# A change to a kernel

A Trainium2 kernel in raw Bass. Each change is traced through the code before it is run; then its result is given, and at the end why.

## The inputs

From the reference program:

~~~python
D_MODEL = 1024
BATCH = 1
SEQ = 2048
DEPTH = 1
DEC_BATCH = 8
DEC_SEQ = 1
PAST_LEN = 4096
PAGE_SIZE = 128
N_META = 16
D_MIX = D_MODEL
D_ATT = D_MIX // 2
D_RNN = D_MIX - D_ATT
HEAD_DIM = 64
N_ATT_HEADS = D_ATT // HEAD_DIM
N_RNN_BLOCKS = 8
RNN_BLOCK = D_RNN // N_RNN_BLOCKS
RNN_CONV = 4
RG_C = 8.0
D_FF = 11 * D_MODEL // 4
FFN_CONV = 3
Q_BLOCK = 128
EPS = 1e-6
ATT_SCALE = HEAD_DIM ** -0.5
FORGET_BIAS_LO = 2.0
FORGET_BIAS_HI = 6.0
D_IN = 3 * D_ATT + N_ATT_HEADS + 2 * D_RNN
SPLIT_IDX = (D_ATT, 2 * D_ATT, 3 * D_ATT, 3 * D_ATT + N_ATT_HEADS, 3 * D_ATT + N_ATT_HEADS + D_RNN)
kernel_name = 'fox_rglru_hymba_decode_step'
~~~

The reference program's inputs, by name, type and shape:

~~~text
x_prompt: float32 [1, 2048, 1024]
x_sample: float32 [8, 1, 1024]
cache_k: float32 [1, 320, 128, 8, 64]
cache_v: float32 [1, 320, 128, 8, 64]
cache_logf: float32 [1, 320, 128, 8]
state_rnn_h: float32 [1, 8, 512]
state_rnn_conv: float32 [1, 8, 3, 512]
state_ffn_conv: float32 [1, 8, 2, 2816]
page_table: int32 [8, 32]
meta_tokens: float32 [16, 1024]
norm_mix: float32 [1, 1024]
w_in: float32 [1, 1024, 2568]
b_forget: float32 [1, 8]
rnn_conv_w: float32 [1, 4, 512]
rnn_conv_b: float32 [1, 512]
w_rg_a: float32 [1, 8, 64, 64]
b_rg_a: float32 [1, 512]
w_rg_x: float32 [1, 8, 64, 64]
b_rg_x: float32 [1, 512]
rg_lambda: float32 [1, 512]
norm_att_out: float32 [1, 512]
norm_rnn_out: float32 [1, 512]
w_out: float32 [1, 1024, 1024]
norm_ffn: float32 [1, 1024]
w_ffn_up: float32 [1, 1024, 5632]
ffn_conv_w: float32 [1, 3, 2816]
ffn_conv_b: float32 [1, 2816]
w_ffn_down: float32 [1, 2816, 1024]
norm_final: float32 [1024]
~~~

## The kernel

This version passes the check below. Parts that the changes do not touch are left out, as marked.

~~~python
from contextlib import ExitStack
import numpy as np
import concourse.bass as bass
from concourse import mybir
F32 = mybir.dt.float32
F32R = mybir.dt.float32r
BF16 = mybir.dt.bfloat16
I32 = mybir.dt.int32
ALU = mybir.AluOpType
ACT = mybir.ActivationFunctionType
AX = mybir.AxisListType
P = 128
# ... lines 13 to 16 left out
NH = 8
# ... lines 18 to 31 left out
NS = 8
# ... lines 33 to 42 left out
NPG = NS * PAGES
# ... lines 44 to 51 left out
def inner_landed(f):
    return 16 * (f // NGR) + 16 + (32 * 4 * NS + 16 if f % NGR >= 3 else 0)
# ... lines 54 to 62 left out
        self.at, self.per, self.base = self.base + self.k, per, self.base + self.k + i * per
# ... lines 64 to 161 left out
def build(nc, a, out):
    ctx = ExitStack()
    with ctx:
# ... lines 165 to 177 left out
        mixT = dram("mixT", (DM, TP))
        x2T = dram("x2T", (DM, TP))
        gT = dram("gT", (DFF, TP))
        qrow = dram("qrow", (NS, DATT))
# ... lines 182 to 188 left out
        prior = sb("prior", [P, P], F32)
# ... lines 190 to 192 left out
        rstate = sb("rstate", [P, 4, 3, NS], F32)
# ... lines 194 to 240 left out
        cb = sb("cb", [P, NS, 1 + PAGES, NH], F32, m2)
        od = sb("od", [P, DATT], F32, m2)
        cnew = sb("cnew", [P, NS, NH], F32, m2)
# ... lines 244 to 281 left out
        fstate = sb("fstate", [P, FC, 2, NS], F32, m3)
# ... lines 283 to 316 left out
        over = sb("over", [P, 6 * KC * P + 4 * P + FC * 4 + FC * 2 * NS + TP + TP + 2 + TP + 2 + 4 * BW + 2 * P - 6 * BW - 2 * FH * P
# ... lines 318 to 367 left out
        phase_end = sem("phase_end")
# ... lines 369 to 377 left out
        va_ld = [sem("va_ld0"), sem("va_ld1")]
# ... lines 379 to 382 left out
        nt = sem("nt")
        na = sem("na")
        sT = sem("sT")
        ex = sem("ex")
        pv = sem("pv")
        dec = x_pad
        rd = sem("rd")
        rd_ld = sem("rd_ld")
        on = sem("on")
        ao_st = [sem("ao_st0"), sem("ao_st1")]
# ... lines 393 to 396 left out
        kpp = sem("kpp")
        kd = sem("kd")
        kf = sem("kf")
        mr = sem("mr")
        de = sem("de")
        dn = sem("dn")
        vd = sem("vd")
        df = sem("df")
        od_s = sem("od_s")
        av = sem("av")
        at_s = sem("at_s")
# ... lines 408 to 420 left out
        mix_at = [32 * 4 * NS + 16] * 8 + [24 * NH + 16, 24 * NH + 32]
# ... lines 422 to 456 left out
        def _(e):
            for s in (*x_st, *t_st, *z_st, r_st, r_gate, r_act, r_y, t_pe, t_ev, pv, kf, df, vd, mr, *ao_st, od_s,
                      at_s, *tt_st, tt_ev, *go_st, gcv, tt_pe, y_tp, y_tk):
# ... lines 460 to 473 left out
            e.dma_start(xin[NMETA:NMETA + NS, 0], a["x_sample"][:, 0, :]).then_inc(x_last, 16)
# ... lines 475 to 509 left out
            def fetch_keys(s, g):
                e.wait_ge(kpp, 16 * s + g - 3)
                e.sem_inc(go, 1)
                fetch_pages("cache_k", Kpg, kg_ld, s, g)
            def fetch_cached_values(s, g):
                e.wait_ge(vd, 16 * s + g + 1)
                e.sem_inc(go, 1)
                fetch_pages("cache_v", Vpg, vg_ld, s, g)
            def sync_head(i, u, order, more):
                for what, n in order:
                    if what == "k" and n < 8 + 8 * min(more, 1) + 8 * (more > 1) and more:
                        fetch_keys(i + 1 + n // 16, n % 16)
                    if what == "v" and n < (20 if more else 16):
                        fetch_cached_values(i + n // 16, n % 16)
                    if what == "values" and more:
                        e.wait_ge(pv, 51 * i + 1)
                        e.sem_inc(go, 1)
                        fetch_values(i + 1, 1 - u)
                    if what == "head" and more > 1:
                        e.wait_ge(prep, 7 * i + 14)
                        e.sem_inc(go, 1)
                        e.wait_ge(dec, i + 3)
                        e.sem_inc(go, 1)
                        fetch_head(i + 2)
                    if what == "query" and more > 1:
                        e.wait_ge(kf, 4 * i + 5)
                        e.sem_inc(go, 1)
                        fetch_query(i + 2, u)
            for st in z_st:
                e.wait_ge(st, 128 + 32 + 1)
            e.wait_ge(f_st, 80)
            e.wait_ge(g_mm, 5 * (NIN - 1))
            e.dma_start(K0[0:HD], kT[0:HD, :]).then_inc(st_ld, 16)
            e.dma_start(K0[HD:P], kT[0:HD, :]).then_inc(st_ld, 16)
            e.dma_start(pgid[:], a["page_table"]).then_inc(pg_ld, 16)
            e.dma_start(pgcol[:], a["page_column"]).then_inc(pg_ld, 16)
            e.wait_ge(r_sc, 4)
            e.dma_start(Qst[0:HD], qT[0:HD, :]).then_inc(st_ld, 16)
            e.dma_start(Qst[HD:P], qT[0:HD, :]).then_inc(st_ld, 16)
            e.wait_ge(r_y, 5)
            e.dma_start(mixT[DM - P:DM, :], RX[:, 3:3 + TP]).then_inc(r_st, 16)
            e.wait_ge(c_att2, 1)
            e.dma_start(Kst2[HD + 2:HD + 4], decayT[:, 0, :]).then_inc(x_first, 16)
            e.wait_ge(pg_ld, 32)
            def fetch_first_keys(g):
                if g >= 4:
                    e.wait_ge(kpp, g - 3)
                fetch_pages("cache_k", Kpg, kg_ld, 0, g)
            e.wait_ge(g_mm, 5 * NIN)
            for g in range(2):
                fetch_first_keys(g)
            e.wait_ge(t_ev, 49)
            e.wait_ge(t_pe, 53)
            fetch_query(0, 0)
            for g in range(2, 4):
                fetch_first_keys(g)
            e.wait_ge(phase_end, 4)
            e.dma_start(cnew[:].rearrange("p s h -> p (s h)"),
                        out["logf_sample"][0, :, 0].rearrange("s h -> (s h)").partition_broadcast(P)).then_inc(lf_ld, 16)
            e.wait_ge(c_att, 1)
            fetch_values(0, 0)
            e.sem_inc(vd, 3)
            for g in range(4, 8):
                fetch_first_keys(g)
            e.wait_ge(prep, 7)
            e.wait_ge(dec, 2)
            e.wait_ge(c_att2, 4)
            fetch_head(1)
            for g in range(8, PAGES // 2):
                fetch_first_keys(g)
                if g == 8:
                    fetch_query(1, 1)
            e.wait_ge(lf_tp, 16)
            e.wait_ge(c_att, 2)
            for g in range(4):
                fetch_cached_values(0, g)
            for g in range(4):
                fetch_keys(1, g)
            sync_head(0, 0, load_order(True, False), 2)
            for ii in range(2):
                for v in range(2):
                    sync_head(2 * ii + 1 + v, 1 - v, load_order(False, False), 2)
# ... lines 592 to 598 stand in the diff
            def fetch_norm(n):
                src = mixT.rearrange("(k p) n -> p k n", p=P)
                if n == 9:
                    e.dma_start(MF[:, 0:4, 9 * HB:TPR], src[:, 0:4, 9 * HB:TPR]).then_inc(mix_ld[n], 16)
                    e.dma_start(MF[:, 4:8, 9 * HB:TP], src[:, 4:8, 9 * HB:TP]).then_inc(mix_ld[n], 16)
                else:
                    e.dma_start(MF[:, :, cols(n, HB)], src[:, :, cols(n, HB)]).then_inc(mix_ld[n], 16)
            def fetch_x2_rows(n, half):
                b, s = n - 10, n % NRS
                src = x2T.rearrange("(k p) n -> p k n", p=P)
                if half == 0 and n >= 10 + NRS:
                    if (n - NRS) % 2 == 0:
                        e.wait_ge(nst, 10 + (n - NRS - 10) // 2 + 1)
                    else:
                        e.wait_ge(nlo, 10 + (n - NRS - 11) // 2 + 1)
                e.wait_ge(xs_st[b // 2], 16 * (4 * half + 4))
                e.dma_start(NR[:, s, 4 * half:4 * half + 4], src[:, 4 * half:4 * half + 4, cols(b, HB)])\
                    .then_inc(nr_ld[s], 16)
            def fetch_first_residual(k):
                m, j, s = k % 2, k // 2, k % NB
                if k >= NB:
                    e.wait_ge(xs_st[s], 16)
                    e.wait_ge(x2_acc, NT + k - NB + 1)
                e.dma_start(XS[:, s], xT[m * P:(m + 1) * P, cols(j)]).then_inc(xs_ld[s], 16)
            def fetch_residual(m):
                for j in range(NB):
                    e.wait_ge(xs_st[j], 16 * m)
                    e.wait_ge(x2_acc, NT + 5 * (m - 1) + j + 1)
                    e.dma_start(XS[:, j], xT[m * P:(m + 1) * P, cols(j)]).then_inc(xs_ld[j], 16)
            fetch_norm(0)
            fetch_v(0, 0)
            fetch_norm(1)
            fetch_norm(2)
            fetch_v(1, 1)
            for n in range(3, 5):
                fetch_norm(n)
            for k in range(NB):
                fetch_first_residual(k)
            for n in range(5, 10):
                fetch_norm(n)
            for k in range(5, 7):
                fetch_first_residual(k)
            e.wait_ge(v_lo, 1)
            fetch_v(2, 0)
            e.wait_ge(v_lo, 2)
            fetch_v(3, 1)
            for k in range(7, 10):
                fetch_first_residual(k)
            e.dma_start(ftab[:], a["ffn_table"]).then_inc(c_ld, 16)
            e.dma_start(fstate[:], a["ffn_state"]).then_inc(c_ld, 16)
            for m in range(2, 8):
                fetch_residual(m)
                e.wait_ge(v_lo, m + 1)
                fetch_v(m + 2, m % 2)
                if m == 5:
                    for n in range(10, 10 + NRS):
                        fetch_x2_rows(n, 0)
            for n in range(10, 20):
                if n >= 10 + NRS:
                    fetch_x2_rows(n, 0)
                fetch_x2_rows(n, 1)
            with e.Fori(1, FC) as f:
                for u in range(2):
                    e.wait_ge(v_lo, 2 * f + 7 + u)
                    e.dma_start(VR[:, u], a["w_up"][f, u]).then_inc(v_ld[u], 16)
            e.wait_ge(v_lo, 52)
            e.wait_ge(u_mm, 5 * 51)
            def fetch_down(n, oc, h):
                if not (isinstance(n, int) and n < 2):
                    e.wait_ge(d_lo, n - 1)
                e.dma_start(DR[:, h], a["w_down"][oc, h]).then_inc(dr_ld[h], 16)
            def fetch_inner(j, q):
                f = FH * j + q
                if j == 0:
                    for st in go_st:
                        e.wait_ge(st, 16 * NB * (q + 1) + 1)
                if f >= NGR:
                    e.wait_ge(gg_lo, f - NGR + 1)
                e.dma_start(GR[f % NGR], gT[2 * q * P:(2 * q + 2) * P, cols(j)].rearrange("(k p) n -> p k n", p=P))\
                    .then_inc(gr_ld[f % NGR], 16)
            def fetch_x2(n, oc, j, v):
                if not (isinstance(n, int) and n < 2):
                    e.wait_ge(y_tp, n)
                e.dma_start(YX[:, v], x2T[bass.ds(oc * P, P), cols(j)]).then_inc(yx_ld[v], 16)
            fetch_inner(0, 0)
            fetch_down(0, 0, 0)
            for q in range(1, 3):
                fetch_inner(0, q)
            e.wait_ge(u_mm, 5 * 52)
            fetch_inner(0, 3)
            fetch_down(1, 0, 1)
            for q in range(4, NGR):
                fetch_inner(0, q)
            for j in range(NB):
                def sync_pair(i, last=False, fills=((), (), (), ())):
                    n, oc = 16 * j + 4 * i, 2 * i
                    ahead = not (last and j == NB - 1)
                    for c in range(4):
                        if c < 2:
                            fetch_down(n + c + 2, oc + 1, c)
                        elif ahead:
                            fetch_down(n + c + 2, 0 if last else oc + 2, c - 2)
                        if c == 1:
                            fetch_x2(8 * j + oc + 1, oc + 1, j, 1)
                        if c == 3 and ahead:
                            fetch_x2(8 * j + oc + 2, 0 if last else oc + 2, j + 1 if last else j, 0)
                        if j < NB - 1:
                            for q in fills[c]:
                                fetch_inner(j + 1, q)
                if j == 0:
                    fetch_down(2, 1, 0)
                    fetch_inner(0, 7)
                    fetch_x2(0, 0, 0, 0)
                    fetch_inner(0, 8)
                    fetch_down(3, 1, 1)
                    for q in range(9, FH):
                        fetch_inner(0, q)
                    fetch_x2(1, 1, 0, 1)
                    e.dma_start(gfin[:], a["norm_final"][0].partition_broadcast(P)).then_inc(nf_ld, 16)
                    fetch_down(4, 2, 0)
                    fetch_down(5, 2, 1)
                    fetch_x2(2, 2, 0, 0)
# ... lines 721 to 727 left out
        def _(e):
# ... lines 729 to 773 left out
            e.sem_inc(phase_end, 1)
# ... lines 775 to 808 left out
            def pool_products(s, v, first, last):
                for g in range(first, last):
# ... lines 811 to 813 left out
                    if done > 3:
                        e.wait_ge(kd, done - 3)
                    if done:
                        e.wait_ge(kpp, done)
                    e.sem_inc(go, 1)
                    e.tensor_tensor(prod[:, g % 4], Kpg[:, g % 4], qb[:, v].unsqueeze(1).to_broadcast([P, 2, DATT]),
                                    ALU.mult).then_inc(kpp, 1)
            pool_products(0, 0, 0, 2)
            e.wait_ge(kpp, 2)
            e.wait_ge(phase_end, 4)
# ... lines 824 to 833 left out
            e.wait_ge(kpp, 4)
# ... lines 835 to 838 left out
            e.wait_ge(kpp, 8)
# ... lines 840 to 842 left out
            e.wait_ge(kpp, 16)
# ... lines 844 to 858 left out
            def pool_head(i, v, more=True):
                e.wait_ge(pv, 51 * i + 1)
                e.wait_ge(kpp, 16 * i + 20)
# ... lines 862 to 864 left out
                e.wait_ge(kpp, 16 * i + 26)
# ... lines 866 to 875 left out
            e.wait_ge(kpp, 16 * NS)
            e.wait_ge(prep, 7 * NH)
            e.sem_inc(phase_end, 1)
            e.wait_ge(phase_end, 8)
# ... lines 880 to 963 left out
        def _(e):
# ... lines 965 to 1001 left out
            e.dma_start(rh0[:, :, 0:NS], a["rnn_h"]).then_inc(c_ld, 16)
# ... lines 1003 to 1011 left out
            def store_pair(c, forget=False):
                for j in range(NB):
# ... lines 1014 to 1017 left out
                    if forget and j == 2:
# ... lines 1019 to 1021 left out
                        e.dma_start(out["logf_sample"][0, :, 0, :], FL[NMETA:NMETA + NS, 16]).then_inc(f_st, 16)
# ... lines 1023 to 1025 left out
                e.dma_start(out["rnn_conv_sample"][0][:, 2, bass.ds(c * P, P)],
                            TS[NMETA:NMETA + NS, 0, 0]).then_inc(t_st[0], 16)
# ... lines 1028 to 1043 left out
            def take_rows(ev, slot, stored, j, kv, c):
# ... lines 1045 to 1055 left out
                if j == NB - 1:
                    e.dma_start(one_k[kv][:, f], TS[NMETA:NMETA + NS, slot, 3]).then_inc(t_st[slot], 16)
            def take_states(ev, slot, stored, c):
# ... lines 1059 to 1064 left out
                e.dma_start(out["rnn_h_sample"][0][:, f], TS[1:1 + NS, slot, 0]).then_inc(t_st[slot], 16)
            for i in range(2):
# ... lines 1067 to 1072 left out
                for u in range(2):
# ... lines 1074 to 1090 left out
                    e.dma_start(qrow[:, bass.ds(c * P, P)], TS[NMETA:NMETA + NS, slot, 0]).then_inc(t_st[slot], 16)
# ... lines 1092 to 1133 left out
            e.sem_inc(phase_end, 1)
            e.wait_ge(phase_end, 4)
            e.sem_inc(ex, 4)
# ... lines 1137 to 1139 left out
                    e.activation(xtp[:, 512 * b:512 * b + 512], PS[:, b, :], ACT.Copy).then_inc(lf_ev, 1)
                for b in range(2):
                    e.wait_ge(lf_tp, 8 * g + b + 3)
                    e.activation(earlier[:, 512 * b:512 * b + 512], PS[:, 4 + b, :], ACT.Copy).then_inc(lf_ev, 1)
                for b in range(2):
                    e.wait_ge(lf_tp, 8 * g + b + 5)
                    e.activation(earlT[:, 512 * b:512 * b + 512], PS[:, 6 + b, :], ACT.Copy).then_inc(lf_ev, 1)
                for b in range(2):
                    e.wait_ge(lf_tp, 8 * g + b + 7)
                    e.activation(cwith[:, 4 * b:4 * b + 4, 4 * g:4 * g + 4],
                                 PS[:, 4 + b, :].rearrange("p (h s g) -> p h s g", h=4, g=PAGES), ACT.Copy).then_inc(lf_ev, 1)
            def sample_exp(s, v):
                e.wait_ge(kf, 4 * s + 5)
                e.sem_inc(go, 1)
                e.activation(sc[:, v], sc[:, v], ACT.Exp).then_inc(de, 1)
            def maxima_row(i, v, g):
                w = min(512, TP - 512 * g)
                e.wait_ge(nt, 5 * i + g + 1)
                e.activation(QA[HD:HD + 2, v, 512 * g:512 * g + w], PS[HD:HD + 2, 3 - g % 2, 0:w], ACT.Copy)\
                    .then_inc(na, 1)
            for g in range(NB):
                maxima_row(0, 0, g)
            def evict(i, u, j):
                w = BW if j < NB - 1 else LASTP
                e.wait_ge(pv, 51 * i + ENDS[j] + 2)
                if j == 0:
                    e.wait_ge(ao_st[u], 8 * (i - u) + 1)
                e.activation(AO[0:HD + 1, u, j * BW:j * BW + w], PS[0:HD + 1, 4 + (u + j) % 2, 0:w], ACT.Copy)\
                    .then_inc(on, 1)
            def row_out(i, u, blocks):
                e.wait_ge(on, 5 * i + blocks + 5)
                w = min(blocks * BW, TPR)
                rows = w // (DEN_W if blocks == NB else 26)
                e.dma_start(RD[0:rows, 0, 0:w // rows], AO[HD:HD + 1, u, 0:w].rearrange("o (p n) -> o p n", p=rows))\
                    .then_inc(rd_ld, 16)
            def turned_out(i, blocks):
                e.wait_ge(rd, 3 * i + 1)
                w = min(blocks * BW, TPR)
                rows = w // (DEN_W if blocks == NB else 26)
                e.dma_start(rdenT[bass.ds(i, 1), 0:w].rearrange("o (p n) -> (o p) n", p=rows), RD[0:rows, 1, 0:w // rows])\
                    .then_inc(rd_ld, 16)
            def spread(i, blocks):
                e.wait_ge(rd_ld, 48 * i + 32)
                w = min(blocks * BW, TPR)
                e.dma_start(rden[0:HD, 0:w], rdenT[bass.ds(i, 1), 0:w].rearrange("o n -> (o n)").partition_broadcast(HD))\
                    .then_inc(rd_ld, 16)
            def store_out(i, u, blocks):
                e.wait_ge(rd, 3 * i + 3)
                w = min(blocks * BW, TPR)
                e.dma_start(mixT[bass.ds(i * HD, HD), 0:w], AO[0:HD, u, 0:w]).then_inc(ao_st[u], 16)
            def store_last():
                e.wait_ge(on, 5 * NH + 5)
                e.dma_start(mixT[(NH - 1) * HD:NH * HD, (NB - 1) * BW:TPR], AO[0:HD, 1, (NB - 1) * BW:TPR])\
                    .then_inc(ao_st[1], 16)
            def act_head(i, u, plan):
                for t, (j, kt, q0, n, kr) in enumerate(TILES):
                    e.wait_ge(sT, 51 * i + t + 1)
                    if t >= 3:
                        e.wait_ge(pv, 51 * i + t - 1)
                    e.activation(PT[0:kr, t % 3, 0:n], PS[0:kr, (u + t) % 2, 0:n], ACT.Exp, scale=0.125).then_inc(ex, 1)
                    for what, n in plan[t - 1] if t else ():
                        if what == "row":
                            maxima_row(i + 1, 1 - u, n)
                        if what == "exps":
                            sample_exp(i + n, (u + n) % 2)
                        h, v, blocks = (i, u, NB - 1) if n else (i - 1, 1 - u, NB)
                        if what == "evict":
                            evict(i, u, n)
                        if what == "evict last":
                            evict(i - 1, 1 - u, NB - 1)
                        if what == "row out":
                            row_out(h, v, blocks)
                        if what == "turned":
                            turned_out(h, blocks)
                        if what == "spread":
                            spread(h, blocks)
                        if what == "store":
                            store_out(h, v, blocks)
            act_head(0, 0, PLANS[0])
            for ii in range(3):
                for v in range(2):
                    act_head(2 * ii + 1 + v, 1 - v, PLANS[1])
            act_head(7, 1, PLANS[2])
            store_last()
            e.wait_ge(ao_st[0], 16 * 4 + 1)
            e.wait_ge(ao_st[1], 16 * 5 + 1)
            e.wait_ge(na, 5 * NH)
            e.wait_ge(ex, 51 * NH + 4)
            e.wait_ge(de, NS)
            e.sem_inc(phase_end, 1)
            e.wait_ge(phase_end, 8)
            def norm_square(n):
                e.wait_ge(mix_ld[n], mix_at[n])
                if n == 9:
                    e.wait_ge(na_s, 1)
                e.activation(SQ[:, :, cols(n, HB)], MF[:, :, cols(n, HB)], ACT.Square).then_inc(nsq, 1)
            def norm_root(n):
                e.wait_ge(nmm, n + 1)
                if n >= 2:
                    e.wait_ge(nsp, nsp0 + n - 1)
                e.activation(NG[:, n % 2], PS[:, 5, 0:QW], ACT.Sqrt, bias=epsT[:], scale=2 / DM).then_inc(nrs, 1)
            def norm_high(n):
                c = cols(n, HB)
                e.wait_ge(nst, n + 1)
                e.activation(MH[:, :, c], MF[:, :, c], ACT.Copy).then_inc(nhi, 1)
            def x2_root(j):
                e.wait_ge(nmm, 10 + j + 1)
                e.activation(R2[:, cols(j)], PS[:, 5 + j % 2, 0:BW], ACT.Sqrt, bias=epsT[:], scale=1 / DM)\
                    .then_inc(nrs, 1)
            def x2_high(n):
                e.wait_ge(nr_ld[n % NRS], rows_landed(n))
                e.wait_ge(u_mm, 35 + (n - 10) // 2 + 1)
                e.activation(MH[:, :, cols(n - 10, HB)], NR[:, n % NRS], ACT.Copy).then_inc(nhi, 1)
            def store_first_sum(k):
                m, j, s = k % 2, k // 2, k % NB
                e.wait_ge(u_ev, k + 6)
                e.dma_start(x2T[m * P:(m + 1) * P, cols(j)], XS[:, s]).then_inc(xs_st[s], 16)
            def store_sum(m, j):
                e.wait_ge(u_ev, 5 * m + j + 6)
                e.dma_start(x2T[m * P:(m + 1) * P, cols(j)], XS[:, j]).then_inc(xs_st[j], 16)
            e.activation(warm[:], epsT[:], ACT.Sqrt)
            norm_square(0)
            for n in range(10):
                norm_root(n)
                if n < 9:
                    norm_square(n + 1)
                if n:
                    norm_high(n - 1)
                if n >= 7:
                    store_first_sum(n - 7)
            norm_high(9)
            for k in range(3, 10):
                store_first_sum(k)
            for m in range(2, 7):
                for j in range(NB):
                    store_sum(m, j)
            store_sum(7, 0)
            for j in range(1, NB):
                store_sum(7, j)
                x2_high(8 + 2 * j)
                x2_high(9 + 2 * j)
                x2_root(j - 1)
            x2_high(18)
            x2_high(19)
            x2_root(NB - 1)
            def act_up(i, u):
                f = 2 * i + u
                def store_inner(j):
                    e.wait_ge(u_ev, 5 * (9 + 2 * f) + j + 6)
                    e.dma_start(gT[bass.ds(f * P, P), cols(j)], GO[:, (u + j) % 2]).then_inc(go_st[(u + j) % 2], 16)
                for j in range(NB):
                    e.wait_ge(gcv, 5 * f + j + 2)
                    s = (u + j) % 2
                    e.activation(GC[:, s], GC[:, s], ACT.Gelu_apprx_tanh).then_inc(gge, 1)
                    if j == 1:
                        e.wait_ge(tt_pe, f + 2)
                        e.wait_ge(tt_st[u], 32 * i + 1)
                        e.activation(TT[:, u], PS[0:TAIL, 7, 0:P], ACT.Copy).then_inc(tt_ev, 1)
                        e.wait_ge(tt_ev, f + 2)
                        e.dma_start(out["ffn_conv_prompt"][0, 0][:, bass.ds(f * P, P)], TT[NMETA - 2:NMETA, u])\
                            .then_inc(tt_st[u], 16)
                        e.dma_start(out["ffn_conv_sample"][0][:, 1, bass.ds(f * P, P)], TT[NMETA:NMETA + NS, u])\
                            .then_inc(tt_st[u], 16)
                    if j:
                        store_inner(j - 1)
                store_inner(NB - 1)
            e.dma_start(out["ffn_conv_sample"][0][:, 0, :], a["state_ffn_conv"][0][:, 1, :]).then_inc(f_st, 16)
            with e.Fori(0, FC // 2) as i:
                for u in range(2):
                    act_up(i, u)
            e.wait_ge(u_mm, 5 * 52)
            rows_of = [(m * P, w) for m, w in ((0, P), (1, P), (2, P), (3, TAIL))]
            def split_down(n, h):
                e.wait_ge(dr_ld[h], 8 * (n - h) + 16)
                if not (isinstance(n, int) and n < 2):
                    e.wait_ge(dk, FH * (n - 1))
                e.activation(DH[h][:], DR[:, h], ACT.Copy).then_inc(d_hi, 1)
            def inner_high(j, q):
                f = FH * j + q
                e.wait_ge(gr_ld[f % NGR], inner_landed(f))
                if f >= RING:
                    e.wait_ge(dk, 176 * (j - 1) + (FH * 14 + 2 * (q - 5) + 2 if q >= 5 else 0))
                e.activation(GH[:, f % RING], GR[f % NGR], ACT.Copy).then_inc(gg_hi, 1)
            def take_sum(n, oc, v):
                e.wait_ge(y_tp, n + 2)
                e.sem_inc(go, 1)
                src = PS[:, 4 + v, :].rearrange("p (m n) -> p m n", n=P)
                e.activation(YT[:, 0:3, bass.ds(oc * P, P)], src[:, 0:3], ACT.Copy)
                e.activation(YT[0:TAIL, 3, bass.ds(oc * P, P)], src[0:TAIL, 3], ACT.Copy)
                one = bass.ds(oc, 1)
                e.wait_ge(y_tk, n + 1)
                e.sem_inc(go, 1)
                for m in range(3):
                    e.activation(ysq[:, m], src[:, m], ACT.Square, accum_out=yq[:, m, one])
                e.activation(ysq[0:TAIL, 3], src[0:TAIL, 3], ACT.Square, accum_out=yq[0:TAIL, 3, one]).then_inc(y_tk, 1)
            def final_root(j):
                e.wait_ge(y_rc, 3 * j + 1)
                e.activation(yr[:, 0:3], yr[:, 0:3], ACT.Sqrt, bias=epsT[:], scale=1.0 / DM)
                e.activation(yr[0:TAIL, 3:4], yr[0:TAIL, 3:4], ACT.Sqrt, bias=epsT[0:TAIL], scale=1.0 / DM)\
                    .then_inc(y_sq, 1)
            def final_store(j):
                yp = out["y_prompt"][0]
                for m, (o, w) in enumerate(rows_of):
                    e.wait_ge(y_nm, 4 * j + m + 2)
                    t = j * BW + o - NMETA
# ... lines 1345 to 1347 left out
                    if hi < w:
                        e.dma_start(out["y_sample"][:, 0, :], YT[hi:hi + NS, m]).then_inc(y_st, 16)
# ... lines 1350 to 1390 left out
        def _(e):
# ... lines 1392 to 1515 left out
            for i in range(2):
                for u in range(2):
# ... lines 1518 to 1524 left out
                    smp = slice(TPR, TPR + NS)
                    for j in range(NB):
# ... lines 1527 to 1541 left out
                        else:
# ... lines 1543 to 1550 left out
                            e.scalar_tensor_tensor(out=r[:, smp], in0=x[:, 3 + TPR:3 + TPR + NS], scalar=tap(3),
# ... lines 1552 to 1592 left out
            e.sem_inc(phase_end, 1)
# ... lines 1594 to 1611 left out
            def page_scores(s, v, g):
                e.wait_ge(kpp, 16 * s + g + 1)
                e.tensor_reduce(sc[:, v, 1 + 2 * g:3 + 2 * g, :], prod[:, g % 4].rearrange("p b (h d) -> p b h d", d=HD), AX.X,
                                ALU.add).then_inc(kd, 1)
# ... lines 1616 to 1622 left out
            for p in range(len(PIECES)):
                piece_max(0, p, (2, 3))
                if p == CACHED[0]:
                    e.wait_ge(phase_end, 4)
# ... lines 1627 to 1632 left out
            e.sem_inc(on, 5)
            new_bias(1)
            e.memset(VA[:, 1, :, HD:HD + 1], 1.0).then_inc(c_att, 1)
            def scores_end(s, v):
                e.wait_ge(kd, 16 * s + 16)
# ... lines 1638 to 1659 left out
            def sample_sums(s, v):
                e.wait_ge(de, s + 1)
# ... lines 1662 to 1665 left out
            def dve_head(i, u, plan):
                def invert(i, rows, w):
                    e.wait_ge(rd_ld, 48 * i + 16)
                    e.reciprocal(RD[0:rows, 1, 0:w], RD[0:rows, 0, 0:w]).then_inc(rd, 1)
                def times(i, u, w, half):
                    e.wait_ge(rd_ld, 48 * i + 48)
                    part = slice(half * (w // 2), w if half else w // 2)
                    e.tensor_tensor(AO[0:HD, u, part], AO[0:HD, u, part], rden[0:HD, part], ALU.mult).then_inc(rd, 1)
                def decay_rows(h, v):
                    e.wait_ge(pv, 51 * h - 50)
# ... lines 1676 to 1708 left out
            def sample_divide(s):
                if isinstance(s, int) and s == 0:
                    e.wait_ge(c_att2, 15)
                e.wait_ge(vd, 16 * s + 20)
# ... lines 1713 to 1716 left out
            def sample_keep(s):
                e.wait_ge(av, s + 1)
                e.tensor_copy(attS[:, :, bass.ds(s, 1)], PS[:, 7, 0:4].unsqueeze(2)).then_inc(at_s, 1)
# ... lines 1720 to 1725 left out
            e.wait_ge(pv, 51 * NH + 1)
            e.reciprocal(AO[HD:HD + 1, 0, 0:LASTP], PS[HD:HD + 1, 4 + NB % 2, 0:LASTP]).then_inc(rd, 1)
            e.wait_ge(ao_st[1], 16 * 4 + 1)
            e.tensor_copy(AO[0:HD, 1, at], PS[0:HD, 4 + NB % 2, 0:LASTP]).then_inc(rd, 1)
            e.wait_ge(rd, 3 * NH + 2)
            e.wait_ge(pv, 51 * NH + 2)
            e.tensor_tensor(AO[0:HD, 1, at], AO[0:HD, 1, at], PS[0:HD, 6, 0:LASTP], ALU.mult).then_inc(on, 1)
            e.wait_ge(at_s, NS + 1)
            e.wait_ge(on, 5 * NH + 5)
            e.wait_ge(kf, 4 * NS + 1)
            e.wait_ge(dn, 2 * NS)
            e.wait_ge(nm, 2 * NH)
            e.sem_inc(phase_end, 1)
            e.wait_ge(phase_end, 8)
# ... lines 1740 to 1800 left out
            with e.Fori(0, FC // 2) as i:
                g_steps.start(i, 2 * (2 * NB + 3 + NB))
                for u in range(2):
# ... lines 1804 to 1809 left out
                    def convolve(j):
# ... lines 1811 to 1823 left out
                        if j == NB - 1:
                            g_steps.inc(ins)
                            d = d[:, LASTP:LASTP + NS]
# ... lines 1827 to 1832 left out
                            ins = e.scalar_tensor_tensor(out=d, in0=x[:, 2 + TPR:2 + TPR + NS], scalar=tap(2), in1=d,
# ... lines 1834 to 1903 left out
        def _(e):
# ... lines 1905 to 2021 left out
            e.sem_inc(phase_end, 1)
            def max_piece(i, v, p, banks):
# ... lines 2024 to 2030 left out
                elif not (isinstance(i, int) and i == 0):
                    e.wait_ge(na, 5 * i)
# ... lines 2033 to 2039 left out
            def maxima_rows(i, g):
                if g == 0:
                    e.wait_ge(nm, 2 * i + 2)
                if g >= 2:
                    e.wait_ge(na, 5 * i + g - 1)
# ... lines 2045 to 2049 left out
                mm.then_inc(nt, 1)
# ... lines 2051 to 2079 left out
            for p in range(len(PIECES)):
                max_piece(0, 0, p, (2, 3))
                if p == CACHED[0]:
                    e.wait_ge(phase_end, 4)
# ... lines 2084 to 2100 left out
            def pe_head(i, u, plan):
                def scores(t):
                    j, kt, q0, n, kr = TILES[t]
                    if t == 0:
                        e.wait_ge(na, 5 * i + 5)
                        e.wait_ge(prep, 7 * i + 7)
                    e.wait_ge(ex, 51 * i + t + 3)
                    o = PS[0:kr, (u + t) % 2]
                    ks, qs = slice(kt * P, kt * P + kr), slice(q0, q0 + n)
                    e.matmul(o[:, 0:n], KA[0:HD + 4, u, ks], QA[0:HD + 4, u, qs], start=True, stop=False)
                    d = min(n, kt * P + P - q0)
                    mm = e.matmul(o[:, 0:n], KB[:, u, ks], QB[:, u, qs], start=False, stop=d <= 0)
                    if d > 0:
                        m = q0 - kt * P
                        mm = e.matmul(o[:, 0:d], identB[0:kr, 0:kr], maskK[0:kr, m:m + d], start=False, stop=True)
                    mm.then_inc(sT, 1)
                def values(t):
                    j, kt, q0, n, kr = TILES[t]
                    if kt == 0:
                        e.wait_ge(on, 5 * i + j + 4)
                        if j == 0:
                            e.wait_ge(va_ld[u], 24 * (i - u) + 48)
                    e.wait_ge(ex, 51 * i + t + 5)
                    o = q0 - j * BW
                    e.matmul(PS[0:HD + 1, 4 + (u + j) % 2, o:o + n], VA[0:kr, u, kt], PT[0:kr, t % 3, 0:n], start=(kt == 0),
                             stop=t in ENDS).then_inc(pv, 1)
                def weight_sum():
                    e.wait_ge(dn, 2 * i + 2)
                    e.wait_ge(at_s, i + 1)
                    e.sem_inc(go, 1)
                    e.matmul(PS[:, 7, 0:1], dwide[:, u], onesF[:, 0:1], start=True, stop=True).then_inc(df, 1)
                def pages(g):
                    if g == 0:
                        e.wait_ge(od_s, 2 * i + 2)
                        if isinstance(i, int) and i == 0:
                            e.wait_ge(c_att2, 7)
                    for b in (2 * g, 2 * g + 1):
                        e.wait_ge(vg_ld[b % 4], 32 * (4 * i + b // 4) + 32)
                    ends = g == PAGES // 4 - 1
                    if ends:
                        e.wait_ge(va_ld[u], 24 * (i - u) + 48)
                        e.sem_inc(go, 1)
                        e.matmul(PS[0:NH, 7, :], scw[0:1, u, 0, :], vnew[:, u], start=False, stop=False)
                    for c in range(4):
                        page = 4 * g + c
                        mm = e.matmul(PS[32 * c:32 * c + 32, 7, :],
                                      scw[:, u, 1 + page:5 + page, :].rearrange("p a h -> p (a h)"),
                                      Vpg[:, (page // 2) % 4, page % 2], start=(g == 0), stop=ends)
                        if c % 2:
                            mm.then_inc(vd, 1)
                scores(0)
                for t in range(len(TILES)):
                    if t + 1 < len(TILES):
                        scores(t + 1)
                    values(t)
                    for what, n in plan[t]:
                        if what == "columns":
                            sample_columns(i - 1 + n)
                        if what == "piece":
                            if n == 2 and plan is not PLANS[0]:
                                e.wait_ge(kf, 4 * i + 5)
                            max_piece(i + 1, 1 - u, n, (2, 3, 6))
                        if what == "turn":
                            turn_max(i + n, (u + n) % 2, 6 + (plan is PLANS[0] and n == 0))
                        if what == "spread max":
                            spread_max(i + n, 6 + (plan is PLANS[0] and n == 0))
                        if what == "row":
                            maxima_rows(i + 1, n)
                        if what == "weight sum":
                            weight_sum()
                        if what == "pages":
                            pages(n)
            def sample_columns(s):
                e.wait_ge(od_s, 2 * s + 3)
                for c in range(4):
                    mm = e.matmul(PS[:, 7, c:c + 1], od[:, c * P:(c + 1) * P], onesF[:, 0:1], start=True, stop=True)
                mm.then_inc(av, 1)
            pe_head(0, 0, PLANS[0])
            for ii in range(3):
                for v in range(2):
                    pe_head(2 * ii + 1 + v, 1 - v, PLANS[1])
            pe_head(7, 1, PLANS[2])
            e.wait_ge(rd, 3 * NH + 1)
            e.matmul(PS[0:HD, 6, 0:LASTP], onesF[HD:HD + 1, 0:HD], AO[HD:HD + 1, 0, 0:LASTP], start=True, stop=True)\
                .then_inc(pv, 1)
            e.wait_ge(pv, 51 * NH + 2)
            e.wait_ge(df, NS + 1)
            e.wait_ge(av, NS)
            e.sem_inc(phase_end, 1)
            e.wait_ge(phase_end, 8)
            def norm_total(n):
                e.wait_ge(nsq, n + 1)
                if n:
                    e.wait_ge(nrs, n)
                for q in range(KC // 2):
                    for g in range(4):
                        o = n * HB + (g % 2) * QW
                        mm = e.matmul(PS[32 * g:32 * g + 32, 5, 0:QW], onesF[:, 0:32],
                                      SQ[:, KC // 2 * (g // 2) + q, o:o + QW], start=(q == 0), stop=(q == KC // 2 - 1))
                mm.then_inc(nmm, 1)
            def norm_spread(n):
                e.wait_ge(nrc, n + 1)
                if n >= 2:
                    e.wait_ge(nst, n - 1)
                for g in range(4):
                    mm = e.matmul(PS[:, 6 + n % 2, QW * g:QW * g + QW], pick[:, g], NG[:, n % 2], start=True, stop=True)
                mm.then_inc(nsp, 1)
            def x2_total(j):
                e.wait_ge(x2_acc, NT + 35 + j + 1)
                e.wait_ge(nrs, max(10 + j - 1, 10))
                e.matmul(PS[:, 5 + j % 2, 0:BW], onesF[:], R2[:, cols(j)], start=True, stop=True).then_inc(nmm, 1)
            def first_dense(k):
                u, j, s = k % 2, k // 2, k % NB
                e.wait_ge(u_ev, k + 1)
                for c in range(KC):
                    for q, (w, x) in enumerate(((VH, MH), (VH, ML), (VL, MH))):
                        mm = e.matmul(PS[:, s, 0:full(j)], w[:, u, c], x[:, c, j * BW:j * BW + full(j)], start=(c == 0 and q == 0),
                                      stop=(c == KC - 1 and q == 2))
                mm.then_inc(u_mm, 1)
            def dense(m, u, j):
                e.wait_ge(u_ev, 5 * m + j + 1)
                for k in range(KC):
                    for q, (w, x) in enumerate(((VH, MH), (VH, ML), (VL, MH))):
                        mm = e.matmul(PS[:, j, 0:full(j)], w[:, u, k], x[:, k, j * BW:j * BW + full(j)], start=(k == 0 and q == 0),
                                      stop=(k == KC - 1 and q == 2))
                mm.then_inc(u_mm, 1)
            norm_total(0)
            e.wait_ge(c_pool, 21)
            for n in range(3):
                norm_total(n + 1)
                norm_spread(n)
            e.wait_ge(v_lo, 2)
            for j in range(NB):
                e.wait_ge(nlo, 2 * j + 2)
                e.wait_ge(nlo_dve, nlo0 + 2 * j + 2)
                for k in (2 * j, 2 * j + 1):
                    first_dense(k)
                    if k + 4 < 10:
                        norm_total(k + 4)
                    if k + 3 < 10:
                        norm_spread(k + 3)
            with e.Fori(1, 3) as i:
                for u in range(2):
                    e.wait_ge(v_lo, 2 * i + u + 1)
                    for j in range(NB):
                        dense(2 * i + u, u, j)
            for m in (6, 7):
                e.wait_ge(v_lo, m + 1)
                for j in range(NB):
                    dense(m, m % 2, j)
                    if m == 7 and j >= 2:
                        x2_total(j - 2)
            e.wait_ge(v_lo, 9)
            for j in range(NB):
                e.wait_ge(nst, 10 + j + 1)
                e.wait_ge(nlo, 10 + j + 1)
                dense(8, 0, j)
                if j < 2:
                    x2_total(j + 3)
            def values_chunk(f, u):
                e.wait_ge(v_lo, 2 * f + 10)
                for j in range(NB):
                    dense(9 + 2 * f, 1, j)
                    if j == 0:
                        e.wait_ge(u_ev, 5 * (8 + 2 * f) + 10)
                        e.wait_ge(tt_ev, f + 1)
                        e.sem_inc(go, 1)
                        e.transpose(PS[0:TAIL, 7, 0:P], GP[u][:, 2 + TP - TAIL:2 + TP], identF[:]).then_inc(tt_pe, 1)
            values_chunk(0, 0)
            with e.Fori(0, 10) as i:
                for u in range(2):
                    f = 2 * i + u + 1
                    e.wait_ge(v_lo, 2 * f + 9)
# ... lines 2274 to 2314 left out
_OUTS = [
    ("y_prompt", (1, SEQ, DM)), ("y_sample", (NS, 1, DM)),
    ("k_prompt", (1, 1, TPR, NH, HD)), ("v_prompt", (1, 1, TPR, NH, HD)), ("logf_prompt", (1, 1, TPR, NH)),
    ("rnn_h_prompt", (1, 1, DRNN)), ("rnn_conv_prompt", (1, 1, 3, DRNN)), ("ffn_conv_prompt", (1, 1, 2, DFF)),
    ("k_sample", (1, NS, 1, NH, HD)), ("v_sample", (1, NS, 1, NH, HD)), ("logf_sample", (1, NS, 1, NH)),
    ("rnn_h_sample", (1, NS, DRNN)), ("rnn_conv_sample", (1, NS, 3, DRNN)), ("ffn_conv_sample", (1, NS, 2, DFF)),
# ... lines 2321 to 2324 left out
def lay_out(x):
# ... lines 2326 to 2330 left out
    order = [chunked(forget)[0]] + [c[12 + i // 2 + 4 * (i % 2)] for i in range(8)]
# ... lines 2332 to 2345 left out
    o["rnn_state"] = x["state_rnn_conv"][0].reshape(NS, 3, 4, P).transpose(3, 2, 1, 0)
    o["rnn_h"] = x["state_rnn_h"][0].reshape(NS, 4, P).transpose(2, 1, 0)
    rows = [x["ffn_conv_w"][0][j] for j in range(3)] + [x["ffn_conv_b"][0]]
    o["ffn_table"] = np.stack(rows).reshape(4, FC, P).transpose(2, 1, 0)
    o["ffn_state"] = x["state_ffn_conv"][0].reshape(NS, 2, FC, P).transpose(3, 2, 1, 0)
# ... lines 2351 to 2370 left out
~~~

## The check

Each version is built for the chip and then run in the instruction-level simulator with its race detector on. The run must end, and the outputs must be finite and agree with the reference within bounds. A version can fail by a data race, a semaphore race, a deadlock, NaN or inf, wrong values, a read of memory that it has not written, or a refusal by the build. The simulator fills memory that was never written with NaN and refuses most reads of bytes that still belong to an earlier tile. The race detector takes semaphore waits and drains, with what follows from them, as order. Queue order serves between TensorE's matmuls and transposes, except in the row-tile case below; on another engine it does not order a compute instruction's write after an earlier compute instruction's read, whatever the distance. It also counts as data races, when nothing orders them, two engines on one PSUM bank and 32-partition quadrant, reads included; two matmuls from different row tiles of one tiling mode into one bank and quadrant; and two Pool instructions in which different Q7 cores both read or both write the same 16 partitions, the cores being counted from each operand's start partition. A wait on an engine's compute instruction covers its earlier compute instructions. Most reads of SBUF or PSUM bytes last written under another tensor's name are refused, padding included.

## Change 1, to the kernel above

~~~diff
--- before.py
+++ after.py
@@ -592,7 +592,16 @@
             sync_head(5, 1, load_order(False, False), 2)
             sync_head(6, 0, load_order(False, False), 1)
             sync_head(7, 1, load_order(False, True), 0)
-            e.wait_ge(phase_end, 8)
+            e.wait_ge(pv, 51 * NH + 1)
+            e.wait_ge(vd, 16 * NS + 4)
+            e.wait_ge(kd, 16 * NS)
+            e.wait_ge(kpp, 16 * NS)
+            e.wait_ge(nt, 5 * NH)
+            e.wait_ge(rd_ld, 48 * NH)
+            e.wait_ge(rd, 3 * NH)
+            e.wait_ge(ao_st[0], 16 * 4 + 1)
+            e.wait_ge(ao_st[1], 16 * 4 + 1)
+            e.wait_ge(av, NS)
             def fetch_v(m, u):
                 src = a["w_out"][m] if m < 8 else a["w_up"][(m - 8) // 2, m % 2]
                 e.dma_start(VR[:, u], src).then_inc(v_ld[u], 16)
~~~

### Trace

1. There is one hunk, on the sync queue. `e.wait_ge(phase_end, 8)` goes, and ten waits on `pv`, `vd`, `kd`, `kpp`, `nt`, `rd_ld`, `rd`, `ao_st[0]`, `ao_st[1]` and `av` replace it. No buffer, bank, shape or increment changes. Affected are the sync DMAs that follow: `fetch_norm` (mixT to `MF`), `fetch_v` (`VR`) and `fetch_first_residual` (`XS`).

2. What did the removed wait cover? The four compute queues each do `e.sem_inc(phase_end, 1)` a second time. ACT does so only after `e.wait_ge(ao_st[0], 16 * 4 + 1)`, `e.wait_ge(ao_st[1], 16 * 5 + 1)`, `na`, `ex` and `de`. DVE waits on `at_s`, `on`, `kf`, `dn` and `nm`. PE waits on `pv` 51*NH+2, `df` and `av`. Pool waits on `kpp` and `prep`. So value 8 implied every one of these, `ao_st[1]` at 81 among them.

3. Can the new waits be met? With NH = NS = 8, `pv` carries an initial increment from the sync loop at the top, then 51 per head, so 409 is reached at the last `values` matmul, and 410 after the extra matmul. `rd` reaches 24 after head 7's two halves of `times`, then 25 and 26. `rd_ld` is 48 per head, 384. `nt` is 5 per head, 40. `kd` and `kpp` are 16 per stream, 128. `av` is one per stream, 8. `vd` is initially 1, then 3 by `e.sem_inc(vd, 3)`, then 16 per stream: four groups with two increments give 8 for PE, and the other half would come from left-out Pool or DVE lines; `sample_divide` waits for 16*7+20 = 132 at the last stream, the same 16*NS+4. None of these depends on a later sync DMA in the printed lines, so no hang shows.

4. Which stores of mixT do the two `ao_st` waits cover? Both start at 1. `store_out` adds 16 on `ao_st[u]` per head: heads 0, 2, 4, 6 take `ao_st[0]` to 65, and heads 1, 3, 5, 7 take `ao_st[1]` to 65. For head 7 that store has `blocks` = NB-1 when done inside its own head, so it leaves block 4 out. `store_last` adds a further 16 on `ao_st[1]`, to 81. The new wait is `e.wait_ge(ao_st[1], 16 * 4 + 1)`, i.e. 65, so it passes before `store_last`.

5. Does another new wait imply `store_last`? Its order is: DVE reciprocal after `pv` 409 (`rd` 25), PE matmul (`pv` 410), DVE product (`on` 45), then the ACT DMA after `e.wait_ge(on, 5 * NH + 5)`. The hunk asks only `pv` 409 and `rd` 24, both before that chain. `av`, `vd`, `kd`, `kpp` and `nt` concern other work. None follows the last store.

6. What does `store_last` write? `mixT[(NH - 1) * HD:NH * HD, (NB - 1) * BW:TPR]`: rows 448 to 511. TPR is 2064. BW is set on a line left out; HB is its half by `x2_high`'s pairing, and 1664 // 26 = 64 rows in `row_out` agrees with BW = 416. Whatever the exact value, the block starts at 4*BW = 8*HB.

7. Who reads those bytes? `fetch_norm(8)` reads columns 8*HB to 9*HB of all eight row chunks; rows 448 to 511 are partitions 64 to 127 of chunk 3. `fetch_norm(9)` reads `src[:, 0:4, 9 * HB:TPR]`, chunk 3 again. Both DMAs overlap the store in DRAM.

8. Does a wait stand between the hunk and these reads? The sync order is `fetch_norm(0)`, `fetch_v(0, 0)`, norms 1 and 2, `fetch_v(1, 1)`, norms 3 and 4, residuals 0 to 4, then norms 5 to 9. `fetch_norm` and `fetch_v` hold no wait. `fetch_first_residual` waits only when `k >= NB`, and those calls come after norm 9. The suspicion stays open: no semaphore orders the store before the read. The Trainium skill's DMA page says a DMA reading what an earlier one wrote must wait on that DMA's completion semaphore; here the issuing queues differ as well.

9. Could the consumer side rescue it? `norm_square(n)` waits on `mix_ld[n]`, the load's own completion. It shows that the load landed, not that it came after the store. ACT's own `ao_st[1]` 81 wait does not hold the sync queue.

10. The remaining places: `MF`, `VR` and `XS` may lie over phase-two buffers such as `AO`, which the tail still uses. The addresses are left out, so no overlap is claimed. Nor are aliases of `v_ld` and `xs_ld` settled.

11. Weighing: the unordered DRAM pair, `store_last` against `fetch_norm(8)` and `fetch_norm(9)`, exists on every schedule. If the loads really go first, stale or unwritten mixT columns could show as NaN or a refused read, but the detector's ordering fault is the certain one. The forecast is a data race on mixT.

Verdict before the run: it fails with a data race (chance of passing: 5 in 100).

### Result

The version failed with a data race.

~~~text
RaceCondition: Single-core race (core 0)
READ(mixT) without proper synchronization with prior op WRITE(mixT) that updates ao_st1 to 81, but this READ only waited on ao_st1 >= 65. Both are SDMA packets (numbered per (queue, engine) ring, over the whole run, in the order their producers registered them): prior is packets on HWDGE queue of Activation (qActDynamicHW) engines 0,1,2,3,4,5,6,7,8,9,10,11,12,13,14,15 (#275 on engine 0); current is packets on HWDGE queue of SP (qSPDynamicHW) engines 0,1,2,3,4,5,6,7,8,9,10,11,12,13,14,15 (#651 on engine 0): different DMA queues, and nothing but a waited semaphore orders packets across queues. R [cut]
Prior Instruction I-12788 : ACT DMACopy wait:S[on]>=45 out=[dt.float32@mixT_set+933504:[[2080, 64], [1, 400]]] in=[dt.float32@AO_set+3744:[[4160, 64], [1, 400]]] queue=qActDynamicHW mode=Copy oob_is_err=True cce_op=AluOpType.bypass single_packet=False ant_dge_precooked=False  update:S[ao_st1]+=16
Current Instruction I-8052 :  SP DMACopy out=[dt.float32@MF_set+1664:[[16640, 128], [2080, 8], [1, 208]]] in=[dt.float32@mixT_set+1664:[[2080, 128], [266240, 8], [1, 208]]] queue=qSPDynamicHW mode=Copy oob_is_err=True cce_op=AluOpType.bypass single_packet=False ant_dge_precooked=True  update:S[va_ld0]+=16
~~~

## Trying a fix

Step 4 found it: the WRITE(mixT), ACT `I-12788` behind `on>=45`, is `store_last`, raising `ao_st1` to 81. The READ, SP `I-8052` at column 1664, is `fetch_norm(8)`, behind the hunk's 65. The message is cut. The hunk's wait must ask for 81, which also covers `fetch_norm(9)`.

~~~diff
--- before.py
+++ after.py
@@ -601,5 +601,5 @@
             e.wait_ge(rd, 3 * NH)
             e.wait_ge(ao_st[0], 16 * 4 + 1)
-            e.wait_ge(ao_st[1], 16 * 4 + 1)
+            e.wait_ge(ao_st[1], 16 * 5 + 1)
             e.wait_ge(av, NS)
             def fetch_v(m, u):
~~~

The count 1 + 4*16 + 16 = 81 is reached only when `store_last` has landed, so both late mixT reads follow it. Nothing on its chain needs a later sync DMA, so no hang is expected. It also implies `on` 45 and the last use of `AO`. What remains is a hidden overlap of `MF`, or a shared load semaphore, with work whose lines are left out; `fetch_norm(0)` to `fetch_norm(7)` drew no earlier report, which makes that less likely. Chance of passing: 85 in 100.

The patched version passed the check.

The run confirms that asking for 81 on `ao_st[1]` closes the race and that nothing hidden behind it fails the check; the patched version was not run on a chip. The patch cures the fault but orders more than the reported race needs: `fetch_norm(0)` to `fetch_norm(7)`, `fetch_v` and the first residuals now also wait for `store_last`, giving up that overlap. Just before `fetch_norm(8)` would be a narrower place for the wait.

## Why change 1 failed

The deciding rule is in the Trainium skill's DMA page: a DMA that reads what an earlier DMA wrote must wait on that DMA's completion semaphore.

Before the change, `e.wait_ge(phase_end, 8)` protected these reads. ACT raises `phase_end` a second time only after its own `e.wait_ge(ao_st[1], 16 * 5 + 1)`, so the sync queue inherited the order. A chip could load old mixT bytes; that is not run.

The trace in hindsight. Steps 4, 5 and 8 decided it and hold.

Step 3 is false in "four groups with two increments give 8 for PE, and the other half would come from left-out Pool or DVE lines". `pages` ends at `g == PAGES // 4 - 1`. The line that sets `PAGES` is left out; it is likely `PAST_LEN` over `PAGE_SIZE`, 4096/128 = 32, which makes eight groups and 16 increments, all from PE. The total 1 + 3 + 128 = 132 stands.

Step 6 inferred `BW` = 416 from `row_out`; the message's offset 1664 = 4*416 confirms it. The overlaps and aliases in step 10 rested on left-out lines. The message shows that norm 8's load raises `va_ld0`, and the pass of the patched version shows that no overlap or shared semaphore there fails the check once the wait asks for 81.

To carry over. When a phase barrier is replaced by a list of individual semaphore waits, compare each threshold with the last increment the barrier implied. Where it falls short, ask whether a later access depends on the work behind the missing increments, such as a store to DRAM, from the same or another queue, that the following loads read.
